# A change to a kernel

A Trainium2 kernel in Tile. Each change is traced through the code before it is run; then its result is given, and at the end why.

## The inputs

From the reference program:

~~~python
D_MODEL = 1024
BATCH = 1
SEQ = 1024
DEPTH = 2
DEC_BATCH = 8
DEC_SEQ = 1
PAST_LEN = 8192
PAGE_SIZE = 128
N_EVEN = (DEPTH + 1) // 2
N_ODD = DEPTH // 2
GLA_HEADS = 4
GLA_DK = D_MODEL // 2 // GLA_HEADS
GLA_DV = D_MODEL // GLA_HEADS
GLA_QK_WIDTH = GLA_HEADS * GLA_DK
GLA_V_WIDTH = GLA_HEADS * GLA_DV
GATE_RANK = 16
GATE_TEMP = 16.0
GLA_CHUNK = 64
SCONV_WIDTH = D_MODEL
SCONV_K = 3
CCONV_WIDTH = D_MODEL
CCONV_K = 31
RMS_EPS = 1e-6
LN_EPS = 1e-5
EVEN_SPLITS = (GLA_QK_WIDTH, GLA_QK_WIDTH, GLA_V_WIDTH, GLA_V_WIDTH, GATE_RANK,
               SCONV_WIDTH, SCONV_WIDTH, SCONV_WIDTH, SCONV_WIDTH)
EVEN_PROJ = sum(EVEN_SPLITS)
EVEN_MIX_WIDTH = GLA_V_WIDTH + SCONV_WIDTH
kernel_name = 'hybrid_gla_shortconv_conformer_decode_step'
_first_inputs = setup_inputs
_narrow_inputs = setup_inputs
~~~

The reference program's inputs, by name, type and shape:

~~~text
x_prompt: float32 [1, 1024, 1024]
x_sample: float32 [8, 1, 1024]
state_gla: float32 [1, 8, 4, 128, 256]
state_sconv: float32 [1, 8, 2, 1024]
state_cconv: float32 [1, 8, 30, 1024]
norm_g: float32 [2, 1024]
w_in_a: float32 [1, 1024, 7184]
w_gate_up: float32 [1, 16, 512]
b_gate_up: float32 [1, 512]
gla_norm_g: float32 [1, 256]
w_sconv: float32 [1, 3, 1024]
w_out_a: float32 [1, 2048, 1024]
w_in_c: float32 [1, 1024, 3072]
b_in_c: float32 [1, 3072]
w_dwconv: float32 [1, 31, 1024]
b_dwconv: float32 [1, 1024]
ln_g: float32 [1, 1024]
ln_b: float32 [1, 1024]
w_out_c: float32 [1, 1024, 1024]
b_out_c: float32 [1, 1024]
final_norm_g: float32 [1024]
~~~

## The kernel

This version passes the check below. Parts that the changes do not touch are left out, as marked.

~~~python
from contextlib import ExitStack
import concourse.bass as bass
import concourse.tile as tile
from concourse import mybir
from concourse._compat import with_exitstack
F32 = mybir.dt.float32
F32R = mybir.dt.float32r
I32 = mybir.dt.int32
AF = mybir.ActivationFunctionType
ALU = mybir.AluOpType
PSUM = bass.MemoryType.PSUM
DRAM = bass.MemoryType.DRAM
P = 128
NP = 1024
ND = 8
NT = NP + ND
CH = [(0, 384), (384, 384), (768, 264)]
KT = 8
H = 4
DV = 256
RANK = 16
RS = 80
VW = DV + RANK
PAD = 30
QS = 128.0 ** -0.5
EPS = 1e-6
LEPS = 1e-5
PAR = {}
_o = 0
for _n, _w in (("g0", 8), ("g1", 8), ("bgu", 4), ("gn", 2), ("wsc", 24), ("bic", 24), ("wdw", 248), ("bdw", 8),
               ("lng", 8), ("lnb", 8), ("boc", 8), ("fg", 8), ("eps", 4)):
    PAR[_n] = _o
    _o += _w
NPAR = _o
CONV = "dp dd pd pp dd dd pp dd".split()
HALVES = ()
DVE_PACE, POOL_PACE = (3.0, 2.69), (3.66, 2.89)
LNEXP, LOG, SILU, SIGMOID = "natural_log_exp_and_others", "natural_log", "silu_and_others", "sigmoid_and_others"
MU_ADD, VAR_ADD = (2,), (0, 1, 2)
FINAL_AT = (1, 0, 1)
HEAD_AT = (6, 3, 1)
OSQ_WAIT, STATE_AT = 4, 1
CENTER_POOL = ((1, 7), (0, 4, 5, 6), (3, 4, 6, 7))
SQ_POOL = ((0, 6), (1, 2, 5, 6, 7), (0, 1, 4, 5))
RMS_AT, RMS_WAIT, GATES_AT = 3, 7, 4
V_ACT = 2
W_AT = (3, 4)
STAGE_AT, BUILD_AT = 4, 10
STRASSEN = range(3, 15)
RING_STAGED, OWN_STAGED = 11, 16
ORDER = "hxw"
GATE_DVE = ((1, 4, 5, 7), (2,), (2, 6))
@with_exitstack
def hybrid_step(ctx, tc, xT, wv, wa, wup, woa, wic, woc, par, ident_d, mask_d, smask_d, sgla, ssc, scc,
                y_o, glap_o, scp_o, ccp_o, glas_o, scs_o, ccs_o):
    nc = tc.nc
    pe, act, dve, pool, sp = nc.tensor, nc.scalar, nc.vector, nc.gpsimd, nc.sync
    ctx.enter_context(tc.manual_schedule(engines={mybir.EngineType.Activation}))
    const = ctx.enter_context(tc.tile_pool(name="const", bufs=1))
    abig = ctx.enter_context(tc.tile_pool(name="abig", bufs=1))
    wp = ctx.enter_context(tc.tile_pool(name="wp", bufs=3))
    ring = ctx.enter_context(tc.tile_pool(name="ring", bufs=25))
    mmp = ctx.enter_context(tc.tile_pool(name="mmp", bufs=4, space=PSUM))
    gp = ctx.enter_context(tc.tile_pool(name="gp", bufs=4, space=PSUM))
    dram = ctx.enter_context(tc.tile_pool(name="dram", bufs=1, space=DRAM))
    cnt = [0]
    def nm(s):
        cnt[0] += 1
        return f"{s}{cnt[0]}"
    def T(shape, dt=F32, s="t"):
        return ring.tile(shape, dt, tag="t", name=nm(s))
    def mm_t():
        return mmp.tile([P, 512], F32, tag="mm", name=nm("mm"))
    def g_t():
        return gp.tile([P, 512], F32, tag="g", name=nm("g"))
    loaded = [None]
    def tables(name):
        if loaded[0] != name:
            act.preload_act_table_set(name)
            loaded[0] = name
    prm = const.tile([P, NPAR], F32, tag="prm", name="prm")
    ident = const.tile([P, P], F32, tag="ident", name="ident")
    mask = const.tile([P, P], I32, tag="mask", name="mask")
    wup_r = const.tile([P, 512], F32R, tag="misc", name="wup_r")[0:RS, :]
    ones_r = const.tile([P, P], F32R, tag="ones", name="ones")
    ones = ones_r.bitcast(F32)
    scp_t = const.tile([P, KT, 2], F32, tag="scp", name="scp_t")
    def pcol(n, i):
        return prm[:, PAR[n] + i:PAR[n] + i + 1]
    o_d = dram.tile([KT, P, NT], F32, tag="o_d", name="o_d")
    y_d = dram.tile([KT, P, NT], F32, tag="y_d", name="y_d")
    x1_d = dram.tile([KT, P, NT], F32, tag="x1_d", name="x1_d")
    dec_d = dram.tile([H, 3, ND, P], F32, tag="dec_d", name="dec_d")
    wh_d = dram.tile([4 * KT, P, KT * P], F32, tag="wh_d", name="wh_d")
    wl_d = dram.tile([4 * KT, P, KT * P], F32, tag="wl_d", name="wl_d")
    jobs = []
    def tick():
        for job in list(jobs):
            if job[1] > 0:
                job[1] -= 1
                continue
            try:
                job[1] = next(job[0]) or 0
            except StopIteration:
                jobs.remove(job)
    def start(gen, wait=0):
        jobs.append([gen, wait])
    def finish():
        while jobs:
            tick()
    def flat(src):
        return src.rearrange("p k c -> p (k c)")
    plan = []
    def plan_w(key, src, e, where=wp):
        plan.append((key, flat(src), src.shape[1] * src.shape[2], e, where))
    def plan_v(h, where=wp):
        for j in range(2):
            plan_w(("v", h, j), wv[h][:, j * 4:(j + 1) * 4, :], pool if h else dve, where)
    def plan_a(i):
        plan_w(("a", i), wa[i], pool)
    plan_v(0)
    plan_v(1, ring)
# ... lines 123 to 129 left out
    def blocks_of(q):
        return [(32, 16), (24, 40)][q % 2][0] + q // 2, [(32, 16), (24, 40)][q % 2][1] + q // 2
    for q in range(2 * KT):
        m0, m1 = blocks_of(q)
        if q in STRASSEN:
            for part, src in (("w0", flat(wa[m0])), ("s0", flat(wa[m1])), ("s1", None), ("w1", None)):
                plan.append(((part, q), src, KT * P, pool, wp))
        else:
            plan_a(m0)
            plan_a(m1)
    staged = [wic[j + i] for i in range(KT) for j in (8, 0)] + [wic[16 + i] for i in range(KT)] + list(
        woc[f] for f in range(KT))
    owned = list(range(RING_STAGED, RING_STAGED + OWN_STAGED))
    for f in range(KT):
        for j in (0, 1):
            plan_w(("o", f, j), woa[f, j], pool)
            if owned:
                plan.append((("stage", owned[0]), flat(staged[owned.pop(0)]), KT * P, pool, wp))
    keys = [("c", j + i) for i in range(KT) for j in (8, 0)] + [("c", 16 + i) for i in range(KT)] + [
        ("f", f) for f in range(KT)]
    for i, key in enumerate(keys):
        if i < RING_STAGED + OWN_STAGED:
            plan.append((key, i, KT * P, None, None))
        else:
            plan_w(key, staged[i], pool)
    raws, parts, used, sums_of = [], [], [0], {}
    def stage_weights():
        for i, src in enumerate(staged[:RING_STAGED]):
            r, h, l = T([P, KT * P], s="pw"), T([P, KT * P], F32R, s="ph"), T([P, KT * P], F32R, s="pl")
            sp.dma_start(out=r, in_=flat(src))
            yield 0
            act.activation(h, r, AF.Copy)
            pool.tensor_tensor(out=l, in0=r, in1=h.bitcast(F32), op=ALU.subtract)
            sp.dma_start(out=wh_d[i], in_=h.bitcast(F32))
            sp.dma_start(out=wl_d[i], in_=l.bitcast(F32))
            yield 0
    def load_ahead(i):
        while len(raws) < min(i, len(plan)):
            _, src, n, e, _ = plan[len(raws)]
            if e is None or src is None:
                raws.append(None)
                continue
            raw = wp.tile([P, 1088], F32, tag="raw", name=nm("wr"), bufs=2)
            sp.dma_start(out=raw[:, :n], in_=src)
            raws.append(raw)
    def split_ahead(i):
        while len(parts) < min(i, len(plan)):
            load_ahead(len(parts) + 2)
            key, src, n, e, where = plan[len(parts)]
            raw = raws[len(parts)]
            if key[0] == "s0":
                pair_sums(key[1])
            if key[0] in ("s0", "s1"):
                raw = sums_of[key[1]][key[0] == "s1"]
            elif key[0] == "w1":
                raw = raws[len(parts) - 2]
            if e is None:
                h = wp.tile([P, 1088], F32R, tag="wh", name=nm("wh"))
                l = wp.tile([P, 1088], F32R, tag="wl", name=nm("wl"))
                sp.dma_start(out=h[:, :n].bitcast(F32), in_=wh_d[src])
                sp.dma_start(out=l[:, :n].bitcast(F32), in_=wl_d[src])
                parts.append((h, l))
                continue
            if where is ring:
                h, l = T([P, n], F32R, s="wh"), T([P, n], F32R, s="wl")
            else:
                h = wp.tile([P, 1088], F32R, tag="wh", name=nm("wh"))
                l = wp.tile([P, 1088], F32R, tag="wl", name=nm("wl"))
            act.activation(h[:, :n], raw[:, :n], AF.Copy)
            e.tensor_tensor(out=l[:, :n], in0=raw[:, :n], in1=h[:, :n].bitcast(F32), op=ALU.subtract)
            parts.append((h, l))
            if key[0] == "stage":
                sp.dma_start(out=wh_d[key[1]], in_=h[:, :n].bitcast(F32))
                sp.dma_start(out=wl_d[key[1]], in_=l[:, :n].bitcast(F32))
    def pair_sums(q):
        if q not in sums_of:
            e0 = next(i for i, p in enumerate(plan) if p[0] == ("w0", q))
            load_ahead(e0 + 2)
            a, b = raws[e0], raws[e0 + 1]
            s0, s1 = T([P, KT * P], s="s0"), T([P, KT * P], s="s1")
            lo, hi = slice(0, 512), slice(512, 1024)
            dve.tensor_tensor(out=s0[:, lo], in0=b[:, lo], in1=b[:, hi], op=ALU.add)
            dve.tensor_tensor(out=s0[:, hi], in0=s0[:, lo], in1=a[:, lo], op=ALU.subtract)
            dve.tensor_tensor(out=s1[:, lo], in0=a[:, lo], in1=b[:, lo], op=ALU.subtract)
            dve.tensor_tensor(out=s1[:, hi], in0=a[:, hi], in1=s0[:, hi], op=ALU.subtract)
            sums_of[q] = s0, s1
    def W(*key, ahead=2):
        while plan[used[0]][0][0] == "stage":
            used[0] += 1
        i = used[0]
        assert plan[i][0] == key, (plan[i][0], key)
        used[0] += 1
        split_ahead(i + 1 + ahead)
        return parts[i]
    def new_a(s):
        return [abig.tile([P, 2 * KT, n], F32R, tag=f"A{c}", name=nm(s)) for c, (_, n) in enumerate(CH)]
    def unit(c, terms, mid=None, into=None, part=(True, True)):
        out = mm_t()[:, :CH[c][1]] if into is None else into
        seq = [(t, p) for p in ORDER for t in terms] if ORDER[0] != "k" else [(t, p) for t in terms for p in ORDER[1:]]
        for i, ((wh, wl, xh, xl), p) in enumerate(seq):
            pe.matmul(out, wl if p == "w" else wh, xl if p == "x" else xh, start=(into is None and i == 0),
                      stop=(part[1] and i == len(seq) - 1))
            if mid and i == mid[0]:
                mid[1]()
        return out
    def a_terms(w, a, c):
        h, l = w
        return [(h[:, k * P:(k + 1) * P], l[:, k * P:(k + 1) * P], a[c][:, k, :], a[c][:, KT + k, :])
                for k in range(KT)]
    def units(w, a):
        for c in range(3):
            yield c, slice(CH[c][0], CH[c][0] + CH[c][1]), unit(c, a_terms(w, a, c))
            tick()
    xk = [T([P, NT], s="x") for _ in range(KT)]
    xf = [T([P, 4, P], s="xf") for _ in range(2)]
    A = new_a("A")
    def split_x(c, k, src, lo, hi):
        act.activation(A[c][:, k, lo:hi], src, AF.Copy, scale=pcol("g0", k))
        dve.scalar_tensor_tensor(out=A[c][:, KT + k, lo:hi], in0=src, scalar=pcol("g0", k),
                                 in1=A[c][:, k, lo:hi].bitcast(F32), op0=ALU.mult, op1=ALU.subtract)
    def load_x(k, lo, hi):
        sp.dma_start(out=xk[k][:, lo:hi], in_=xT[:, k, lo:hi])
    load_ahead(1)
    sp.dma_start(out=prm, in_=par)
    for j in range(2):
        load_ahead(j + 1)
        sp.dma_start(out=xf[j], in_=xT[:, j * 4:j * 4 + 4, 0:P])
    parts_of = [(0, P, CH[0][1]), (1, 0, CH[1][1]), (2, 0, CH[2][1])]
    for c, lo, hi in parts_of:
# ... lines 259 to 266 left out
    def split_rest():
        for c, lo, hi in parts_of:
            for k in range(KT):
                split_x(c, k, xk[k][:, CH[c][0] + lo:CH[c][0] + hi], lo, hi)
                if c and k % 4 == 3:
                    yield
    sp.dma_start(out=ident, in_=ident_d)
    sp.dma_start(out=mask, in_=mask_d)
    smask = T([P, NT], s="smask")
    sp.dma_start(out=smask, in_=smask_d)
# ... lines 277 to 283 left out
    def v_proj(h):
        w, width = [W("v", h, j, ahead=2 - j if h else 1 - j) for j in range(2)], VW if h == 0 else DV
        V = [T([P, 4, DV], s="V") for _ in range(2)]
# ... lines 287 to 314 left out
    def v_dec(h, vd):
        ps = g_t()
        vT[h] = const.tile([P, 2, ND], F32, tag="vT", name=nm("vT"), bufs=3)
        for hf in range(2):
            pe.transpose(ps[:, hf * ND:(hf + 1) * ND], vd[:, hf * P:(hf + 1) * P], ident[:ND, :ND])
        act.activation(vT[h].rearrange("p a t -> p (a t)"), ps[:, 0:2 * ND], AF.Copy)
        yield
    def rstd_chain(ps, out, inv_n, eps_i):
        tables(LNEXP)
        act.activation(out, ps, AF.Ln, bias=pcol("eps", eps_i), scale=inv_n)
        act.activation(ps, ps, AF.Identity, bias=pcol("eps", 2 + eps_i), scale=-0.5 * inv_n)
        act.activation(out, out, AF.Exp, scale=-0.5)
        dve.tensor_tensor(out=ps, in0=ps, in1=out, op=ALU.mult)
        dve.tensor_tensor(out=ps, in0=ps, in1=out, op=ALU.mult)
        dve.scalar_tensor_tensor(out=out, in0=ps, scalar=1.5, in1=out, op0=ALU.add, op1=ALU.mult)
    def colsum(terms, c):
        lo, n = CH[c]
        ps = g_t()
        for i, t in enumerate(terms):
            pe.matmul(ps[:, :n], ones, t, start=(i == 0), stop=(i == len(terms) - 1))
        return ps[:, :n]
    def in_parts(t):
        h, l = T([P, NT], F32R, s="sh"), T([P, NT], F32R, s="sl")
        act.activation(h, t, AF.Copy)
        pool.tensor_tensor(out=l, in0=t, in1=h.bitcast(F32), op=ALU.subtract)
        return h, l
    def colsum_parts(hl, c):
        lo, n = CH[c]
        ps = g_t()
        for i, t in enumerate(hl):
            pe.matmul(ps[:, :n], ones_r, t[:, lo:lo + n], start=(i == 0), stop=(i == 1))
        return ps[:, :n]
# ... lines 347 to 365 left out
        for c, (lo, n) in enumerate(CH):
# ... lines 367 to 385 left out
    G = {}
    def gates(h):
        la = T([P, NT], s="la")
        tm = T([P, NT], s="tm")
        for lo, n in CH:
# ... lines 391 to 396 left out
        act.activation(tm, tm, AF.Exp, scale=-1.0)
# ... lines 398 to 404 left out
        act.activation(E1, b, AF.Exp, scale=1.0 / 16)
# ... lines 406 to 411 left out
        act.activation(E2, b, AF.Exp, scale=-1.0 / 16)
        act.activation(E3, E3, AF.Exp, scale=1.0 / 16)
        sm = const.tile([P, 32], F32, tag="sm", name=nm("sm"), bufs=2)
# ... lines 415 to 424 left out
    def kq_proj(h):
        qe, ke, kd, sm = G[h]
        for c, s, ps in units(W("a", 4 + h), A):
            dve.tensor_tensor(out=ke[:, s], in0=ps, in1=ke[:, s], op=ALU.mult)
            dve.tensor_tensor(out=kd[:, s], in0=ps, in1=kd[:, s], op=ALU.mult)
        for c, s, ps in units(W("a", h), A):
            dve.scalar_tensor_tensor(out=qe[:, s], in0=ps, scalar=QS, in1=qe[:, s], op0=ALU.mult, op1=ALU.mult)
    SG = {}
    def gla(h, V):
        qe, ke, kd, sm = G[h]
        dq = const.tile([P, 3, ND], F32, tag="dq", name=nm("dq"), bufs=2)
# ... lines 436 to 460 left out
        ps = g_t()
# ... lines 462 to 464 left out
        sp.dma_start(out=dec_d[h].rearrange("j b d -> (j b) d"), in_=dqT)
# ... lines 466 to 471 left out
        s0 = [T([P, ND, P], s="s0") for _ in range(2)]
        for hf in range(2):
            sp.dma_start(out=s0[hf], in_=sgla[h, hf])
        yield
        S = [T([P, 4, DV], s="S") for _ in range(2)]
# ... lines 477 to 491 left out
        sp.dma_start(out=glap_o[h], in_=sv(7))
        o = [T([P, NT], s="o") for _ in range(2)]
        for Q in range(2):
            for hf in range(2):
                ps = g_t()
                hs = slice(hf * P, (hf + 1) * P)
                for j in range(4):
                    p_ = Q * 4 + j
                    lo = Q * 512 + j * P
                    pe.matmul(ps[:, j * P:(j + 1) * P], V[Q][:, j, hs], scT[:, Q, j * P:(j + 1) * P],
                              start=True, stop=(p_ == 0))
                    if p_ > 0:
                        pe.matmul(ps[:, j * P:(j + 1) * P], sv(p_ - 1)[:, hs], qe[:, lo:lo + P], start=False, stop=True)
                act.activation(o[hf][:, Q * 512:(Q + 1) * 512], ps, AF.Copy)
            yield
        for hf in range(2):
            pool.tensor_tensor(out=s0[hf], in0=s0[hf], in1=abc, op=ALU.mult)
            for b in range(ND):
                dve.scalar_tensor_tensor(out=s0[hf][:, b, :], in0=kbc[:, b, :], scalar=vT[h][:, hf, b:b + 1],
                                         in1=s0[hf][:, b, :], op0=ALU.mult, op1=ALU.add)
            sp.dma_start(out=glas_o[h, hf], in_=s0[hf])
        yield
        pr = kbc
        for hf in range(2):
            pool.tensor_tensor(out=pr, in0=s0[hf], in1=qbc, op=ALU.mult)
            dve.tensor_reduce(out=o[hf][:, NP:], in_=pr, axis=mybir.AxisListType.X, op=ALU.add)
        sq = T([P, NT], s="osq")
        rso = T([P, NT], s="rso")
# ... lines 520 to 522 left out
        hl = in_parts(sq)
        yield OSQ_WAIT
        for c, (lo, n) in enumerate(CH):
            rstd_chain(colsum_parts(hl, c), rso[:, lo:lo + n], 1.0 / DV, 0)
        for hf in range(2):
            dve.scalar_tensor_tensor(out=o[hf], in0=o[hf], scalar=pcol("gn", hf), in1=rso, op0=ALU.mult, op1=ALU.mult)
            dve.tensor_tensor(out=o[hf], in0=o[hf], in1=SG[h, hf], op=ALU.mult)
            sp.dma_start(out=o_d[2 * h + hf], in_=o[hf])
    def g_proj(h):
        for hf in range(2):
            sg = T([P, NT], s="sg")
            for c, s, ps in units(W("a", 8 + 2 * h + hf), A):
                dve.tensor_tensor(out=sg[:, s], in0=ps, in1=rs[:, s], op=ALU.mult)
            tables(SILU)
            act.activation(sg, sg, AF.Silu)
            SG[h, hf] = sg
    start(split_rest())
    tick()
    start(input_rms(), RMS_AT)
    Vs = [v_proj(0)]
    start(gates(0), GATES_AT)
    Vs.append(v_proj(1))
    for h in range(H):
        kq_proj(h)
# ... lines 547 to 550 left out
        if h + 2 < H:
            Vs.append(v_proj(h + 2))
    sscs = const.tile([P, KT, 2, ND], F32, tag="ident", name="sscs")
    scs_t = const.tile([P, KT, 2, ND], F32, tag="mask", name="scs_t")
    sp.dma_start(out=sscs, in_=ssc)
    cupd = const.tile([P, 2, KT, ND], F32, tag="al", name="cupd")
    cu_t, pd = cupd[:, 0], cupd[:, 1]
    late = const.tile([P, 512], F32, tag="misc", name="late")
    cf = late[:, 0:KT * 32].rearrange("p (k r j) -> p k r j", k=KT, r=2)
    ccp_t = late[:, KT * 32:KT * (32 + PAD)].rearrange("p (k j) -> p k j", k=KT)
    def conv_state():
        for j in range(2):
            st = T([P, 4, PAD, ND], s="cst")
            pr = T([P, 4, PAD, ND], s="cpr")
            sp.dma_start(out=st, in_=scc[:, j * 4:j * 4 + 4])
            sp.dma_start(out=ccs_o[:, j * 4:j * 4 + 4, 0:PAD - 1, :], in_=st[:, :, 1:PAD, :])
            yield 1
            for i in range(4):
                w = prm[:, PAR["wdw"] + (j * 4 + i) * 31:PAR["wdw"] + (j * 4 + i) * 31 + PAD]
                pool.tensor_tensor(out=pr[:, i], in0=st[:, i], in1=w.unsqueeze(2).to_broadcast([P, PAD, ND]), op=ALU.mult)
                dve.tensor_reduce(out=pd[:, j * 4 + i, :], in_=pr[:, i].rearrange("p j b -> p b j"),
                                  axis=mybir.AxisListType.X, op=ALU.add)
                yield
        bdw = prm[:, PAR["bdw"]:PAR["bdw"] + KT]
        dve.tensor_tensor(out=pd, in0=pd, in1=bdw.unsqueeze(2).to_broadcast([P, KT, ND]), op=ALU.add)
        wd = prm[:, PAR["wdw"]:PAR["wdw"] + KT * 31].rearrange("p (k j) -> p k j", j=31)
        ev, od = wd[:, :, 0:31:2], wd[:, :, 1:30:2]
        dve.tensor_tensor(out=cf[:, :, 0, 0:15], in0=od, in1=ev[:, :, 0:15], op=ALU.subtract)
        dve.tensor_scalar(out=cf[:, :, 0, 15:16], in0=ev[:, :, 15:16], scalar1=-1.0, scalar2=None, op0=ALU.mult)
        dve.tensor_tensor(out=cf[:, :, 1, 1:16], in0=od, in1=ev[:, :, 1:16], op=ALU.subtract)
        dve.tensor_scalar(out=cf[:, :, 1, 0:1], in0=ev[:, :, 0:1], scalar1=-1.0, scalar2=None, op0=ALU.mult)
    TQ, T1 = {}, {}
    def build_t():
        n = CH[0][1]
        for k in range(4):
            a, b = T([P, 2 * n], s="xa"), T([P, 2 * n], s="xb")
            for t, kk in ((a, k), (b, k + 4)):
                sp.dma_start(out=t, in_=xT[:, kk, 0:2 * n])
                act.activation(t, t, AF.Copy, scale=pcol("g0", kk))
            ts = [T([P, 2, n], F32R, s="tq") for _ in range(3)]
            tf = T([P, 2 * n], s="tf")
            f = [tf[:, :n], tf[:, n:], b[:, :n]]
            yield
            dve.tensor_tensor(out=f[1], in0=b[:, n:], in1=a[:, n:], op=ALU.subtract)
            dve.tensor_tensor(out=a[:, n:], in0=a[:, n:], in1=a[:, :n], op=ALU.subtract)
            dve.tensor_tensor(out=f[0], in0=b[:, n:], in1=a[:, n:], op=ALU.subtract)
            dve.tensor_tensor(out=f[2], in0=b[:, :n], in1=f[0], op=ALU.subtract)
            for j in range(3):
                act.activation(ts[j][:, 0, :], f[j], AF.Copy)
                pool.tensor_tensor(out=ts[j][:, 1, :], in0=f[j], in1=ts[j][:, 0, :].bitcast(F32), op=ALU.subtract)
            for j in range(3):
                TQ[j + 2, k] = ts[j]
            T1[k] = a[:, n:]
            yield
    built = build_t()
    start(built, BUILD_AT)
    def first_pair():
        while any(job[0] is built for job in jobs):
            tick()
        for k in range(4):
            act.activation(A[1][:, k, :], T1[k], AF.Copy)
            dve.tensor_tensor(out=A[1][:, KT + k, :], in0=T1[k], in1=A[1][:, k, :].bitcast(F32), op=ALU.subtract)
    def put_back():
        lo, n = CH[1]
        for k in range(4):
            if k % 2 == 0:
                x = T([P, 2, n], s="xp")
                sp.dma_start(out=x, in_=xT[:, k:k + 2, lo:lo + n])
            split_x(1, k, x[:, k % 2], 0, n)
    def x_quarter(c, k0):
        return [(A[c][:, k0 + k, :], A[c][:, KT + k0 + k, :]) for k in range(4)]
    def product(w, half, xs):
        h, l = w
        out = mm_t()[:, :CH[0][1]]
        for i, (p, k) in enumerate((p, k) for p in ORDER for k in range(4)):
            ws = slice((half * 4 + k) * P, (half * 4 + k + 1) * P)
            pe.matmul(out, (l if p == "w" else h)[:, ws], xs[k][p == "x"], start=(i == 0), stop=(i == 11))
        tick()
        return out
    def add(out, ps, t):
        dve.tensor_tensor(out=out, in0=ps, in1=t, op=ALU.add)
    def pair_products(q, take, d0, d1, done):
        n = CH[0][1]
        e0 = used[0]
        w0 = W("w0", q)
        s0, s1 = W("s0", q, ahead=1), W("s1", q, ahead=0)
        if q == STRASSEN[0]:
            first_pair()
        u = T([P, 2, n], s="u2")
        r00, r01 = d0[0][:, d0[1]:d0[1] + n], d0[0][:, d0[1] + n:d0[1] + 2 * n]
        r10, r11 = d1[0][:, d1[1]:d1[1] + n], d1[0][:, d1[1] + n:d1[1] + 2 * n]
        tq = lambda j: [(TQ[j, k][:, 0, :], TQ[j, k][:, 1, :]) for k in range(4)]
        act.activation(u[:, 0], product(w0, 0, x_quarter(0, 0)), AF.Copy)
        take(0, 2, unit(2, a_terms(w0, A, 2)))
        add(r00, product(w0, 1, x_quarter(0, 4)), u[:, 0])
        w1 = W("w1", q, ahead=0)
        add(u[:, 1], product(s0, 1, tq(2)), u[:, 0])
        p5 = product(s0, 0, x_quarter(1, 0))
        add(r01, p5, u[:, 1])
        split_ahead(e0 + 5)
        add(r10, product(s1, 0, tq(3)), u[:, 1])
        add(r11, p5, r10)
        take(1, 2, unit(2, a_terms(w1, A, 2)))
        add(r10, product(w1, 1, tq(4)), r10)
        done(1, slice(0, 2 * n))
        if q + 1 in STRASSEN:
            pair_sums(q + 1)
        add(r01, product(s1, 1, x_quarter(1, 4)), r01)
        done(0, slice(0, 2 * n))
    def pair_units(q, take, *_):
        for m, j in enumerate(blocks_of(q)):
            i = used[0]
            left = next((k for k, p in enumerate(plan[i + 1:]) if p[0][0] == "w0"), 9)
            for c, s, ps in units(W("a", j, ahead=min(2, left)), A):
                take(m, c, ps)
    Bm = []
    def gated_parts(k, src=None):
        if src is None:
            src = T([P, NT], s="yl")
            sp.dma_start(out=src, in_=y_d[k])
        bh = T([P, NT], F32R, s="bh")
        bl = T([P, NT], F32R, s="bl")
        act.activation(bh, src, AF.Copy)
        (pool, dve)[k % 2].tensor_tensor(out=bl, in0=src, in1=bh.bitcast(F32), op=ALU.subtract)
        Bm.append((bh, bl))
    def all_parts():
        for k in range(KT - 1):
            gated_parts(k)
            yield
    for i in range(KT):
        cs = T([P, NT], s="cs")
        ch = T([P, 2 + NT], s="ch")
        pool.memset(ch[:, 0:2], 0.0)
        cuts = [slice(lo, lo + n) for lo, n in CH]
        def take_ch(m, c, ps):
            s = cuts[c]
            if m:
                dve.tensor_tensor(out=ch[:, s.start + 2:s.stop + 2], in0=ps, in1=cs[:, s], op=ALU.mult)
            else:
                dve.tensor_tensor(out=cs[:, s], in0=ps, in1=rs2[:, s], op=ALU.mult)
        def done_ch(m, s):
            if m == 0:
                dve.tensor_tensor(out=cs[:, s], in0=cs[:, s], in1=rs2[:, s], op=ALU.mult)
                d = ch[:, s.start + 2:s.stop + 2]
                dve.tensor_tensor(out=d, in0=d, in1=cs[:, s], op=ALU.mult)
        def take_gz(m, c, ps):
            s = cuts[c]
            dve.tensor_tensor(out=(gt, zs)[m][:, s], in0=ps, in1=rs[:, s], op=ALU.mult)
        def done_gz(m, s):
            t = (gt, zs)[m]
            dve.tensor_tensor(out=t[:, s], in0=t[:, s], in1=rs[:, s], op=ALU.mult)
        q = 2 * i
        (pair_products if q in STRASSEN else pair_units)(q, take_ch, (cs, 0), (ch, 2), done_ch)
        w3 = [pcol("wsc", i * 3 + j) for j in range(3)]
        y = cs
        act.activation(y[:, :NP], ch[:, 0:NP], AF.Copy, scale=w3[0])
        for j in (1, 2):
            dve.scalar_tensor_tensor(out=y[:, :NP], in0=ch[:, j:j + NP], scalar=w3[j], in1=y[:, :NP],
                                     op0=ALU.mult, op1=ALU.add)
        act.activation(y[:, NP:], sscs[:, i, 0, :], AF.Copy, scale=w3[0])
        dve.scalar_tensor_tensor(out=y[:, NP:], in0=sscs[:, i, 1, :], scalar=w3[1], in1=y[:, NP:],
                                 op0=ALU.mult, op1=ALU.add)
        dve.scalar_tensor_tensor(out=y[:, NP:], in0=ch[:, NP + 2:], scalar=w3[2], in1=y[:, NP:],
                                 op0=ALU.mult, op1=ALU.add)
        pool.tensor_copy(scp_t[:, i, :], ch[:, NP:NP + 2])
        pool.tensor_copy(scs_t[:, i, 0, :], sscs[:, i, 1, :])
        pool.tensor_copy(scs_t[:, i, 1, :], ch[:, NP + 2:])
        gt = T([P, NT], s="gt")
        zs = T([P, NT], s="zs")
        if i == KT - 1:
            put_back()
            start(all_parts(), 1)
        (pair_products if q + 1 in STRASSEN else pair_units)(q + 1, take_gz, (gt, 0), (zs, 0), done_gz)
        tables(SILU)
        act.activation(zs, zs, AF.Silu)
        pool.tensor_tensor(out=y, in0=y, in1=gt, op=ALU.mult)
        pool.tensor_tensor(out=y, in0=y, in1=zs, op=ALU.mult)
        if i < KT - 1:
            sp.dma_start(out=y_d[i], in_=y)
    sp.dma_start(out=scp_o, in_=scp_t)
    sp.dma_start(out=scs_o, in_=scs_t)
    finish()
    gated_parts(KT - 1, y)
    O = new_a("O")
    for c, (lo, n) in enumerate(CH):
        for j in range(4):
            t = T([P, 2, 384], s="ol")
            sp.dma_start(out=t[:, :, :n], in_=o_d[2 * j:2 * j + 2, :, lo:lo + n].rearrange("k p n -> p k n"))
            act.activation(O[c][:, 2 * j:2 * j + 2, :], t[:, :, :n], AF.Copy)
            dve.tensor_tensor(out=O[c][:, KT + 2 * j:KT + 2 * j + 2, :], in0=t[:, :, :n],
                              in1=O[c][:, 2 * j:2 * j + 2, :].bitcast(F32), op=ALU.subtract)
    x1 = []
    ss1 = T([P, NT], s="ss1")
    X = []
    def x1_stat(c):
        lo, n = CH[c]
        rstd_chain(colsum([ss1[:, lo:lo + n]], c), ss1[:, lo:lo + n], 1.0 / 1024, 0)
    def x1_norm(c):
        lo, n = CH[c]
        s = slice(lo, lo + n)
        for k in range(KT):
            dve.scalar_tensor_tensor(out=x1[k][:, s], in0=x1[k][:, s], scalar=pcol("g1", k), in1=ss1[:, s],
                                     op0=ALU.mult, op1=ALU.mult)
            act.activation(X[c][:, k, :], x1[k][:, s], AF.Copy)
            (dve, pool)[k % 2].tensor_tensor(out=X[c][:, KT + k, :], in0=x1[k][:, s], in1=X[c][:, k, :].bitcast(F32),
                                             op=ALU.subtract)
    start(conv_state(), STATE_AT)
    start(stage_weights(), STAGE_AT)
    def y_terms(w, c):
        s = slice(CH[c][0], CH[c][0] + CH[c][1])
        return [(w[0][:, k * P:(k + 1) * P], w[1][:, k * P:(k + 1) * P], Bm[k][0][:, s], Bm[k][1][:, s])
                for k in range(KT)]
    for f in range(KT):
        xt = T([P, NT], s="x1")
        sp.dma_start(out=xt, in_=xT[:, f, :])
        x1.append(xt)
        last = f == KT - 1
        wo = W("o", f, 0)
        sums = [None] * 3
        if not last:
            for c in range(3):
                sums[c] = unit(c, a_terms(wo, O, c), part=(True, False))
                tick()
        wy = W("o", f, 1, ahead=1 if last else 2)
        for c, (lo, n) in enumerate(CH):
            s = slice(lo, lo + n)
            if last:
                ps = unit(c, y_terms(wy, c) + a_terms(wo, O, c), (20, lambda c=c: x1_stat(c - 1)) if c else None)
            else:
                ps = unit(c, y_terms(wy, c), into=sums[c])
                tick()
            dve.tensor_tensor(out=xt[:, s], in0=ps, in1=xt[:, s], op=ALU.add)
            if f == 0:
# ... lines 784 to 788 left out
            if last:
                sp.dma_start(out=x1_d[f][:, s], in_=xt[:, s])
                if c == 1:
                    finish()
                    X = new_a("X")
                    x1_norm(0)
                elif c == 2:
                    x1_norm(1)
        if not last:
            sp.dma_start(out=x1_d[f], in_=xt)
    tt = [None] * KT
    bg = {dve: [], pool: []}
    def taps(i):
        wd = prm[:, PAR["wdw"] + i * 31:PAR["wdw"] + (i + 1) * 31]
        return lambda j: wd[:, 2 * j:2 * j + 1], lambda r, j: cf[:, i, r, j:j + 1]
    cms, ready = {}, set()
    def conv_sum(e, i, u, lo, hi):
        n = hi - lo
        ev, _ = taps(i)
# ... lines 808 to 810 left out
        e.tensor_tensor(out=us, in0=u[:, 0, lo:hi + 15], in1=u[:, 1, lo:hi + 15], op=ALU.add)
        yield (0.65, 1.2)[e is pool] * n / 512
        if e is dve:
            acc = g_t()[:, :n]
            act.activation(acc, us[:, 0:n], AF.Identity, scale=ev(0), bias=pcol("bdw", i))
# ... lines 816 to 827 left out
    def joined(e, i, lo):
        other = dve if e is pool else pool
        while (i, lo) not in ready:
            drain(other, 0.1)
        return cms[i, lo]
    def conv_diff(e, i, u, lo, hi):
        n = hi - lo
        _, df = taps(i)
# ... lines 836 to 862 left out
    sums = {}
# ... lines 864 to 876 left out
    def drain(e, budget, half=1):
        q = bg[e]
        while q and budget > 0 and q[0][1] <= half:
            try:
                budget -= next(q[0][0])
            except StopIteration:
                q.pop(0)
    def background(c, z=0):
        drain(dve, CH[c][1] / 384 * DVE_PACE[z])
        drain(pool, CH[c][1] / 384 * POOL_PACE[z])
    def conv(i, u):
        cuts = ((0, 256), (256, 512)) if i in HALVES else ((0, 512),)
        for h, (lo, hi) in enumerate(cuts):
            for fn, e in ((conv_sum, CONV[i][0]), (conv_diff, CONV[i][1])):
                e = pool if e == "p" else dve
                bg[e].append((fn(e, i, u, lo, hi), h))
    def perm(t, lo, hi):
        return t[:, :, lo:hi].rearrange("p r m -> p m r")
    def pairs(t):
        return t.rearrange("p (m r) -> p m r", r=2)
    for i in range(KT):
        sg = T([P, NT], s="sig")
        for c, s, ps in units(W("c", 8 + i), X):
# ... lines 900 to 907 left out
        for c, s, ps in units(W("c", i), X):
# ... lines 909 to 921 left out
    sp.dma_start(out=ccp_o, in_=ccp_t)
    sp.dma_start(out=ccs_o[:, :, PAD - 1, :], in_=cu_t)
    ZS = [None] * KT
    M = [None] * 3
    mean, var = {}, {}
    def ln_mu(c):
        lo, n = CH[c]
        ts = [t[1][:, lo:lo + n] for t in sums.values()]
        if c in MU_ADD:
            dve.tensor_tensor(out=ts[0], in0=ts[0], in1=ts[1], op=ALU.add)
            ts = ts[:1]
        mu = colsum(ts, c)
        mean[c] = T([P, 384], s="nmu")[:, :n]
        act.activation(mean[c], mu, AF.Copy, scale=-1.0 / 1024)
    def ln_center(c):
        lo, n = CH[c]
# ... lines 938 to 950 left out
    def ln_var(c):
        vs = [var[c][:, 0], var[c][:, 1]]
        if c in VAR_ADD:
            dve.tensor_tensor(out=vs[0], in0=vs[0], in1=vs[1], op=ALU.add)
            vs = vs[:1]
        rstd_chain(colsum(vs, c), mean[c], 1.0 / 1024, 1)
    def ln_act(c):
        s = slice(CH[c][0], CH[c][0] + CH[c][1])
        tables(SILU)
        for k in range(KT):
            dve.tensor_tensor(out=tt[k][:, s], in0=tt[k][:, s], in1=mean[c], op=ALU.mult)
            act.activation(tt[k][:, s], tt[k][:, s], AF.Silu, scale=pcol("lng", k), bias=pcol("lnb", k))
            if k < KT - 2:
                ln_gate(c, k)
    def ln_gate(c, k):
        s = slice(CH[c][0], CH[c][0] + CH[c][1])
        (dve if k in GATE_DVE[c] else pool).tensor_tensor(out=tt[k][:, s], in0=tt[k][:, s], in1=ZS[k][:, s], op=ALU.mult)
    def ln_split(c):
        ln_gate(c, KT - 2)
        ln_gate(c, KT - 1)
        lo, n = CH[c]
        s = slice(lo, lo + n)
        M[c] = abig.tile([P, 2 * KT, n], F32R, tag=f"A{c}", name=nm("M"))
        for k in range(KT):
            act.activation(M[c][:, k, :], tt[k][:, s], AF.Copy)
            dve.tensor_tensor(out=M[c][:, KT + k, :], in0=tt[k][:, s], in1=M[c][:, k, :].bitcast(F32),
                              op=ALU.subtract)
    def splits():
        split_ahead(len(parts) + 1)
    def conv_end(half):
        for _ in range(2):
            drain(dve, 1e9, half)
            drain(pool, 1e9, half)
    after = {('z', 4, 2): [(conv_end, 1)],
# ... lines 985 to 994 left out
             ('f', 2, 0): [(ln_split, 2)]}
    def hooks(*key):
        for fn, *args in after.pop(key, ()):
            fn(*args)
# ... lines 999 to 1002 left out
        for c, (lo, n) in enumerate(CH):
# ... lines 1004 to 1011 left out
    FP = (1, 5, 6)
    sqs = {}
    def out_c(c, f, w):
        lo, n = CH[c]
        s = slice(lo, lo + n)
        xt = x2[f]
        ps = unit(c, a_terms(w, M, c))
# ... lines 1019 to 1030 left out
    def final(c):
        lo, n = CH[c]
# ... lines 1033 to 1037 left out
        Y = abig.tile([P, KT, n], F32, tag=f"A{max(c - 1, 0)}", name=nm("Y")) if c else None
# ... lines 1039 to 1067 left out
_OUTS = [(P, KT, NT), (H, P, DV), (P, KT, 2), (P, KT, PAD), (H, 2, P, ND, P), (P, KT, 2, ND), (P, KT, PAD, ND)]
OUT_NAMES = [f"out_{i}_dram" for i in range(len(_OUTS))]
def _layout(inp):
    import numpy as np
    def cols(a):
        return a.reshape(-1, P).T
    x = np.concatenate([inp["x_prompt"][0], inp["x_sample"][:, 0]], axis=0)
    xT = x.T.reshape(KT, P, NT).transpose(1, 0, 2)
    def blocks(w):
        kk, n = w.shape
        return w.reshape(kk // P, P, n // P, P).transpose(2, 1, 0, 3)
    w = inp["w_in_a"][0]
    q, k, v, g, al, hb, gb, gc, zb = np.split(w, np.cumsum([512, 512, 1024, 1024, 16, 1024, 1024, 1024])[:8], axis=1)
    wa = np.concatenate([blocks(t) for t in (q, k, g, hb, gb, gc, zb)], axis=0)
# ... lines 1082 to 1085 left out
    eps = np.tile(np.array([[EPS, LEPS, -0.5 * EPS, -0.5 * LEPS]], np.float32), (P, 1))
# ... lines 1087 to 1098 left out
        np.eye(P, dtype=np.float32), mask, smask, inp["state_gla"][0].reshape(ND, H, P, 2, P).transpose(1, 3, 4, 0, 2),
# ... lines 1100 to 1102 left out
def kernel(**inputs):
# ... lines 1104 to 1108 left out
    for i, a in enumerate(_layout({k: np.asarray(v) for k, v in inputs.items()})):
# ... lines 1110 to 1112 left out
        args.append(nc.dram_tensor(name, a.shape, mybir.dt.from_np(a.dtype), kind="ExternalInput").ap())
    args = [args[0], args[1:1 + H], *args[1 + H:]]
    for n, shape in zip(OUT_NAMES, _OUTS):
        args.append(nc.dram_tensor(n, shape, F32, kind="ExternalOutput").ap())
# ... lines 1117 to 1129 left out
~~~

## The check

Each version is built for the chip and then run in the instruction-level simulator with its race detector on. The run must end, and the outputs must be finite and agree with the reference within bounds. A version can fail by a data race, a semaphore race, a deadlock, NaN or inf, wrong values, a read of memory that it has not written, or a refusal by the build. The simulator fills memory that was never written with NaN and refuses most reads of bytes that still belong to an earlier tile. Tile gives a tile its slot at its first write; tiles of one tag take their slots in the order in which the code first writes them, while other ready work may be reordered; a deadlock over slots is found when the kernel is built.

## Change 1, to the kernel above

~~~diff
--- before.py
+++ after.py
@@ -45,9 +45,9 @@
 RMS_AT, RMS_WAIT, GATES_AT = 3, 7, 4
 V_ACT = 2
 W_AT = (3, 4)
-STAGE_AT, BUILD_AT = 4, 10
+STAGE_AT, BUILD_AT = (12, 7), 6
 STRASSEN = range(3, 15)
-RING_STAGED, OWN_STAGED = 11, 16
+EARLY, STAGED = 9, 24
 ORDER = "hxw"
 GATE_DVE = ((1, 4, 5, 7), (2,), (2, 6))
 @with_exitstack
@@ -87,12 +87,11 @@
     scp_t = const.tile([P, KT, 2], F32, tag="scp", name="scp_t")
     def pcol(n, i):
         return prm[:, PAR[n] + i:PAR[n] + i + 1]
-    o_d = dram.tile([KT, P, NT], F32, tag="o_d", name="o_d")
-    y_d = dram.tile([KT, P, NT], F32, tag="y_d", name="y_d")
+    o_d = [dram.tile([P, 2 * KT, n], F32, tag=f"o_d{c}", name=f"o_d{c}") for c, (_, n) in enumerate(CH)]
+    y_d = dram.tile([KT - 1, 2, P, NT], F32, tag="y_d", name="y_d")
     x1_d = dram.tile([KT, P, NT], F32, tag="x1_d", name="x1_d")
     dec_d = dram.tile([H, 3, ND, P], F32, tag="dec_d", name="dec_d")
-    wh_d = dram.tile([4 * KT, P, KT * P], F32, tag="wh_d", name="wh_d")
-    wl_d = dram.tile([4 * KT, P, KT * P], F32, tag="wl_d", name="wl_d")
+    wl_d = dram.tile([STAGED, P, KT * P], F32, tag="wl_d", name="wl_d")
     jobs = []
     def tick():
         for job in list(jobs):
@@ -132,41 +131,38 @@
     for q in range(2 * KT):
         m0, m1 = blocks_of(q)
         if q in STRASSEN:
-            for part, src in (("w0", flat(wa[m0])), ("s0", flat(wa[m1])), ("s1", None), ("w1", None)):
-                plan.append(((part, q), src, KT * P, pool, wp))
+            for part, src, e in (("w0", flat(wa[m0]), dve), ("s0", flat(wa[m1]), pool), ("s1", None, pool),
+                                 ("w1", None, dve)):
+                plan.append(((part, q), src, KT * P, e, wp))
         else:
             plan_a(m0)
             plan_a(m1)
     staged = [wic[j + i] for i in range(KT) for j in (8, 0)] + [wic[16 + i] for i in range(KT)] + list(
         woc[f] for f in range(KT))
-    owned = list(range(RING_STAGED, RING_STAGED + OWN_STAGED))
     for f in range(KT):
-        for j in (0, 1):
+        for j in (1, 0) if f == 0 else (0, 1):
             plan_w(("o", f, j), woa[f, j], pool)
-            if owned:
-                plan.append((("stage", owned[0]), flat(staged[owned.pop(0)]), KT * P, pool, wp))
     keys = [("c", j + i) for i in range(KT) for j in (8, 0)] + [("c", 16 + i) for i in range(KT)] + [
         ("f", f) for f in range(KT)]
     for i, key in enumerate(keys):
-        if i < RING_STAGED + OWN_STAGED:
-            plan.append((key, i, KT * P, None, None))
+        if i < STAGED:
+            plan.append((key, flat(staged[i]), KT * P, i, wp))
         else:
             plan_w(key, staged[i], pool)
     raws, parts, used, sums_of = [], [], [0], {}
-    def stage_weights():
-        for i, src in enumerate(staged[:RING_STAGED]):
-            r, h, l = T([P, KT * P], s="pw"), T([P, KT * P], F32R, s="ph"), T([P, KT * P], F32R, s="pl")
-            sp.dma_start(out=r, in_=flat(src))
+    def stage_weights(lo, hi):
+        for i in range(lo, hi):
+            r, h = T([P, KT * P], s="pw"), T([P, KT * P], F32R, s="ph")
+            sp.dma_start(out=r, in_=flat(staged[i]))
             yield 0
             act.activation(h, r, AF.Copy)
-            pool.tensor_tensor(out=l, in0=r, in1=h.bitcast(F32), op=ALU.subtract)
-            sp.dma_start(out=wh_d[i], in_=h.bitcast(F32))
-            sp.dma_start(out=wl_d[i], in_=l.bitcast(F32))
+            dve.tensor_tensor(out=r, in0=r, in1=h.bitcast(F32), op=ALU.subtract)
+            sp.dma_start(out=wl_d[i], in_=r)
             yield 0
     def load_ahead(i):
         while len(raws) < min(i, len(plan)):
             _, src, n, e, _ = plan[len(raws)]
-            if e is None or src is None:
+            if src is None:
                 raws.append(None)
                 continue
             raw = wp.tile([P, 1088], F32, tag="raw", name=nm("wr"), bufs=2)
@@ -183,24 +179,17 @@
                 raw = sums_of[key[1]][key[0] == "s1"]
             elif key[0] == "w1":
                 raw = raws[len(parts) - 2]
-            if e is None:
-                h = wp.tile([P, 1088], F32R, tag="wh", name=nm("wh"))
-                l = wp.tile([P, 1088], F32R, tag="wl", name=nm("wl"))
-                sp.dma_start(out=h[:, :n].bitcast(F32), in_=wh_d[src])
-                sp.dma_start(out=l[:, :n].bitcast(F32), in_=wl_d[src])
-                parts.append((h, l))
-                continue
             if where is ring:
                 h, l = T([P, n], F32R, s="wh"), T([P, n], F32R, s="wl")
             else:
                 h = wp.tile([P, 1088], F32R, tag="wh", name=nm("wh"))
                 l = wp.tile([P, 1088], F32R, tag="wl", name=nm("wl"))
             act.activation(h[:, :n], raw[:, :n], AF.Copy)
-            e.tensor_tensor(out=l[:, :n], in0=raw[:, :n], in1=h[:, :n].bitcast(F32), op=ALU.subtract)
+            if isinstance(e, int):
+                sp.dma_start(out=l[:, :n].bitcast(F32), in_=wl_d[e])
+            else:
+                e.tensor_tensor(out=l[:, :n], in0=raw[:, :n], in1=h[:, :n].bitcast(F32), op=ALU.subtract)
             parts.append((h, l))
-            if key[0] == "stage":
-                sp.dma_start(out=wh_d[key[1]], in_=h[:, :n].bitcast(F32))
-                sp.dma_start(out=wl_d[key[1]], in_=l[:, :n].bitcast(F32))
     def pair_sums(q):
         if q not in sums_of:
             e0 = next(i for i, p in enumerate(plan) if p[0] == ("w0", q))
@@ -214,8 +203,6 @@
             dve.tensor_tensor(out=s1[:, hi], in0=a[:, hi], in1=s0[:, hi], op=ALU.subtract)
             sums_of[q] = s0, s1
     def W(*key, ahead=2):
-        while plan[used[0]][0][0] == "stage":
-            used[0] += 1
         i = used[0]
         assert plan[i][0] == key, (plan[i][0], key)
         used[0] += 1
@@ -236,8 +223,8 @@
         h, l = w
         return [(h[:, k * P:(k + 1) * P], l[:, k * P:(k + 1) * P], a[c][:, k, :], a[c][:, KT + k, :])
                 for k in range(KT)]
-    def units(w, a):
-        for c in range(3):
+    def units(w, a, cs=(0, 1, 2)):
+        for c in cs:
             yield c, slice(CH[c][0], CH[c][0] + CH[c][1]), unit(c, a_terms(w, a, c))
             tick()
     xk = [T([P, NT], s="x") for _ in range(KT)]
@@ -527,7 +514,12 @@
         for hf in range(2):
             dve.scalar_tensor_tensor(out=o[hf], in0=o[hf], scalar=pcol("gn", hf), in1=rso, op0=ALU.mult, op1=ALU.mult)
             dve.tensor_tensor(out=o[hf], in0=o[hf], in1=SG[h, hf], op=ALU.mult)
-            sp.dma_start(out=o_d[2 * h + hf], in_=o[hf])
+            high = SG[h, hf].bitcast(F32R)
+            act.activation(high, o[hf], AF.Copy)
+            pool.tensor_tensor(out=o[hf], in0=o[hf], in1=SG[h, hf], op=ALU.subtract)
+            for c, (lo, n) in enumerate(CH):
+                sp.dma_start(out=o_d[c][:, 2 * h + hf, :], in_=SG[h, hf][:, lo:lo + n])
+                sp.dma_start(out=o_d[c][:, KT + 2 * h + hf, :], in_=o[hf][:, lo:lo + n])
     def g_proj(h):
         for hf in range(2):
             sg = T([P, NT], s="sg")
@@ -553,6 +545,15 @@
     sscs = const.tile([P, KT, 2, ND], F32, tag="ident", name="sscs")
     scs_t = const.tile([P, KT, 2, ND], F32, tag="mask", name="scs_t")
     sp.dma_start(out=sscs, in_=ssc)
+    wsc = prm[:, PAR["wsc"]:PAR["wsc"] + 3 * KT].rearrange("p (k j) -> p k j", j=3)
+    def old_taps():
+        pool.tensor_copy(scs_t[:, :, 0, :], sscs[:, :, 1, :])
+        for j in range(2):
+            pool.tensor_tensor(out=sscs[:, :, j, :], in0=sscs[:, :, j, :],
+                               in1=wsc[:, :, j:j + 1].to_broadcast([P, KT, ND]), op=ALU.mult)
+        pool.tensor_tensor(out=sscs[:, :, 0, :], in0=sscs[:, :, 0, :], in1=sscs[:, :, 1, :], op=ALU.add)
+        yield
+    start(old_taps(), 3)
     cupd = const.tile([P, 2, KT, ND], F32, tag="al", name="cupd")
     cu_t, pd = cupd[:, 0], cupd[:, 1]
     late = const.tile([P, 512], F32, tag="misc", name="late")
@@ -602,6 +603,7 @@
                 TQ[j + 2, k] = ts[j]
             T1[k] = a[:, n:]
             yield
+    start(stage_weights(0, EARLY), STAGE_AT[0])
     built = build_t()
     start(built, BUILD_AT)
     def first_pair():
@@ -634,8 +636,6 @@
         e0 = used[0]
         w0 = W("w0", q)
         s0, s1 = W("s0", q, ahead=1), W("s1", q, ahead=0)
-        if q == STRASSEN[0]:
-            first_pair()
         u = T([P, 2, n], s="u2")
         r00, r01 = d0[0][:, d0[1]:d0[1] + n], d0[0][:, d0[1] + n:d0[1] + 2 * n]
         r10, r11 = d1[0][:, d1[1]:d1[1] + n], d1[0][:, d1[1] + n:d1[1] + 2 * n]
@@ -660,23 +660,18 @@
     def pair_units(q, take, *_):
         for m, j in enumerate(blocks_of(q)):
             i = used[0]
-            left = next((k for k, p in enumerate(plan[i + 1:]) if p[0][0] == "w0"), 9)
-            for c, s, ps in units(W("a", j, ahead=min(2, left)), A):
+            left = next((k for k, p in enumerate(plan[i + 1:]) if p[0][0] == "s0"), 9)
+            for c, s, ps in units(W("a", j, ahead=min(2, left)), A, (0, 2, 1) if q == 2 * KT - 1 else (0, 1, 2)):
                 take(m, c, ps)
+                if q + 1 == STRASSEN[0] and m and c == 1:
+                    pair_sums(q + 1)
+                    first_pair()
     Bm = []
-    def gated_parts(k, src=None):
-        if src is None:
-            src = T([P, NT], s="yl")
-            sp.dma_start(out=src, in_=y_d[k])
-        bh = T([P, NT], F32R, s="bh")
-        bl = T([P, NT], F32R, s="bl")
-        act.activation(bh, src, AF.Copy)
-        (pool, dve)[k % 2].tensor_tensor(out=bl, in0=src, in1=bh.bitcast(F32), op=ALU.subtract)
-        Bm.append((bh, bl))
     def all_parts():
         for k in range(KT - 1):
-            gated_parts(k)
-            yield
+            Bm.append([T([P, NT], F32R, s="b") for _ in range(2)])
+            for j in range(2):
+                sp.dma_start(out=Bm[k][j].bitcast(F32), in_=y_d[k, j])
     for i in range(KT):
         cs = T([P, NT], s="cs")
         ch = T([P, 2 + NT], s="ch")
@@ -703,42 +698,45 @@
         (pair_products if q in STRASSEN else pair_units)(q, take_ch, (cs, 0), (ch, 2), done_ch)
         w3 = [pcol("wsc", i * 3 + j) for j in range(3)]
         y = cs
-        act.activation(y[:, :NP], ch[:, 0:NP], AF.Copy, scale=w3[0])
-        for j in (1, 2):
-            dve.scalar_tensor_tensor(out=y[:, :NP], in0=ch[:, j:j + NP], scalar=w3[j], in1=y[:, :NP],
-                                     op0=ALU.mult, op1=ALU.add)
-        act.activation(y[:, NP:], sscs[:, i, 0, :], AF.Copy, scale=w3[0])
-        dve.scalar_tensor_tensor(out=y[:, NP:], in0=sscs[:, i, 1, :], scalar=w3[1], in1=y[:, NP:],
-                                 op0=ALU.mult, op1=ALU.add)
-        dve.scalar_tensor_tensor(out=y[:, NP:], in0=ch[:, NP + 2:], scalar=w3[2], in1=y[:, NP:],
-                                 op0=ALU.mult, op1=ALU.add)
-        pool.tensor_copy(scp_t[:, i, :], ch[:, NP:NP + 2])
-        pool.tensor_copy(scs_t[:, i, 0, :], sscs[:, i, 1, :])
-        pool.tensor_copy(scs_t[:, i, 1, :], ch[:, NP + 2:])
+        def conv3(i, y, ch, w3):
+            act.activation(y[:, :NP], ch[:, 0:NP], AF.Copy, scale=w3[0])
+            act.activation(y[:, NP:], sscs[:, i, 0, :], AF.Copy)
+            pool.tensor_copy(scp_t[:, i, :], ch[:, NP:NP + 2])
+            pool.tensor_copy(scs_t[:, i, 1, :], ch[:, NP + 2:])
+            yield 1
+            for j, n in ((1, NP), (2, NT)):
+                dve.scalar_tensor_tensor(out=y[:, :n], in0=ch[:, j:j + n], scalar=w3[j], in1=y[:, :n],
+                                         op0=ALU.mult, op1=ALU.add)
+                yield 1
+        start(conv3(i, y, ch, w3))
         gt = T([P, NT], s="gt")
         zs = T([P, NT], s="zs")
         if i == KT - 1:
             put_back()
-            start(all_parts(), 1)
+            all_parts()
         (pair_products if q + 1 in STRASSEN else pair_units)(q + 1, take_gz, (gt, 0), (zs, 0), done_gz)
         tables(SILU)
         act.activation(zs, zs, AF.Silu)
         pool.tensor_tensor(out=y, in0=y, in1=gt, op=ALU.mult)
         pool.tensor_tensor(out=y, in0=y, in1=zs, op=ALU.mult)
         if i < KT - 1:
-            sp.dma_start(out=y_d[i], in_=y)
+            high = gt.bitcast(F32R)
+            act.activation(high, y, AF.Copy)
+            pool.tensor_tensor(out=y, in0=y, in1=gt, op=ALU.subtract)
+            sp.dma_start(out=y_d[i, 0], in_=gt)
+            sp.dma_start(out=y_d[i, 1], in_=y)
     sp.dma_start(out=scp_o, in_=scp_t)
     sp.dma_start(out=scs_o, in_=scs_t)
     finish()
-    gated_parts(KT - 1, y)
+    Bm.append([T([P, NT], F32R, s="b") for _ in range(2)])
+    for lo, n in CH:
+        s = slice(lo, lo + n)
+        act.activation(Bm[-1][0][:, s], y[:, s], AF.Copy)
+        dve.tensor_tensor(out=Bm[-1][1][:, s], in0=y[:, s], in1=Bm[-1][0][:, s].bitcast(F32), op=ALU.subtract)
     O = new_a("O")
-    for c, (lo, n) in enumerate(CH):
+    for c in (0, 2, 1):
         for j in range(4):
-            t = T([P, 2, 384], s="ol")
-            sp.dma_start(out=t[:, :, :n], in_=o_d[2 * j:2 * j + 2, :, lo:lo + n].rearrange("k p n -> p k n"))
-            act.activation(O[c][:, 2 * j:2 * j + 2, :], t[:, :, :n], AF.Copy)
-            dve.tensor_tensor(out=O[c][:, KT + 2 * j:KT + 2 * j + 2, :], in0=t[:, :, :n],
-                              in1=O[c][:, 2 * j:2 * j + 2, :].bitcast(F32), op=ALU.subtract)
+            sp.dma_start(out=O[c][:, j * 4:j * 4 + 4, :].bitcast(F32), in_=o_d[c][:, j * 4:j * 4 + 4, :])
     x1 = []
     ss1 = T([P, NT], s="ss1")
     X = []
@@ -755,7 +753,7 @@
             (dve, pool)[k % 2].tensor_tensor(out=X[c][:, KT + k, :], in0=x1[k][:, s], in1=X[c][:, k, :].bitcast(F32),
                                              op=ALU.subtract)
     start(conv_state(), STATE_AT)
-    start(stage_weights(), STAGE_AT)
+    start(stage_weights(EARLY, STAGED), STAGE_AT[1])
     def y_terms(w, c):
         s = slice(CH[c][0], CH[c][0] + CH[c][1])
         return [(w[0][:, k * P:(k + 1) * P], w[1][:, k * P:(k + 1) * P], Bm[k][0][:, s], Bm[k][1][:, s])
@@ -765,19 +763,27 @@
         sp.dma_start(out=xt, in_=xT[:, f, :])
         x1.append(xt)
         last = f == KT - 1
-        wo = W("o", f, 0)
         sums = [None] * 3
-        if not last:
-            for c in range(3):
-                sums[c] = unit(c, a_terms(wo, O, c), part=(True, False))
-                tick()
-        wy = W("o", f, 1, ahead=1 if last else 2)
-        for c, (lo, n) in enumerate(CH):
+        if f == 0:
+            wy, wo = W("o", f, 1), W("o", f, 0, ahead=1)
+            for ks in (slice(0, KT - 1), slice(KT - 1, KT)):
+                for c in (0, 2, 1):
+                    sums[c] = unit(c, y_terms(wy, c)[ks], into=sums[c], part=(True, False))
+                    tick()
+        else:
+            wo = W("o", f, 0)
+            if not last:
+                for c in range(3):
+                    sums[c] = unit(c, a_terms(wo, O, c), part=(True, False))
+                    tick()
+            wy = W("o", f, 1, ahead=1 if last else 2)
+        for c in (0, 2, 1) if f == 0 else range(3):
+            lo, n = CH[c]
             s = slice(lo, lo + n)
             if last:
                 ps = unit(c, y_terms(wy, c) + a_terms(wo, O, c), (20, lambda c=c: x1_stat(c - 1)) if c else None)
             else:
-                ps = unit(c, y_terms(wy, c), into=sums[c])
+                ps = unit(c, y_terms(wy, c) if f else a_terms(wo, O, c), into=sums[c])
                 tick()
             dve.tensor_tensor(out=xt[:, s], in0=ps, in1=xt[:, s], op=ALU.add)
             if f == 0:
~~~

### Trace

1. Hunks in diff order.
   - Constants: build wait goes 10 to 6, and staging splits into `EARLY`=9 and `STAGED`=24.
   - DRAM: `o_d` becomes three tiles `[P,16,n]`, `y_d` becomes `[7,2,P,NT]`, `wh_d` goes, and `wl_d` has 24 rows.
   - Plan: w0/w1 subtract on `dve`, the "stage" entries go, f=0 takes o1 before o0, and the first 24 "c" entries carry an int.
   - `stage_weights` uses two ring tiles and writes only `wl_d`. `split_ahead` fetches `l` by DMA.
   - `units` gains a chunk order.
   - `gla` writes high parts over `SG` and low parts over `o`.
   - `old_taps` and `conv3` are jobs.
   - `first_pair` moves into q=2.
   - `all_parts` loads 14 ring tiles. `O` is loaded straight by DMA.
   - f=0 accumulates y terms first.

2. Plan and `W` order. At f=0 the plan holds ("o",0,1), ("o",0,0), and the calls are `W("o", f, 1), W("o", f, 0, ahead=1)`, so the assert holds. With first index i, after `split_ahead(i+3)` the three `wh` slots hold i, i+1, i+2, and the second call asks for i+3 again. f=1 makes i+3 and i+4 after f=0's matmuls are issued. Without stage entries, `used` and `plan` stay aligned, so dropping the skip loop is sound.

3. Does the changed `left` overfill slots before q=3? At q=2, m=0, the following plan is a, w0, s0, so left=2 and the slots hold m0, m1, w0. Splitting w0 loads raw e0+1 beside raw e0, filling both raw slots. At m=1 left=1, so nothing new is split. `pair_sums(3)` then finds both raws live. `W("w0")` splits s0 and s1 into the slots of m0 and m1. Splitting w1 loads raw e0+4 into a's slot, while `raws[len(parts) - 2]` is b, still held. This closes.

4. `first_pair` overwrites `A[1][:, 0:4]` and its low parts after q=2's last chunk-1 unit. The remaining unit reads A[2]. Build runs at ticks 7 to 14 and stops at 15, while this call comes after tick 16, so `T1` and `TQ` exist. `put_back` still restores before q=15.

5. Staged weights. `stage_weights(0, 9)` and `(9, 24)` cover rows 0..23, exactly the int entries. Early items load at tick 13+2j and finish at 14+2j, ending at tick 30. Late items load at 8+2j, and item 14 is processed at tick 37. f=0 gives 9 ticks and f=1..6 give 6 each, 45 in all. The first c entry is split at `W("o", 7, 0)` with ahead 2, so every write is issued earlier and the Tile DRAM dependency orders it. `h` is recomputed by the same Copy from the same source, so h and l still match.

6. Is an unrounded low part harmful? `r`, `o[hf]` and `y` now hold fp32 residuals that reach F32R tiles through `.bitcast(F32)` DMAs. Any operand rounding acts on a residual that is already small, so its effect is far below the high part. The Trainium skill does not say how F32R rounds. The DMA through a bitcast is the form already used for `h` and `l`.

7. `gla` tail. `dve` multiplies o by SG, then `act` writes `high` over SG, then `pool` subtracts SG from o. These are tile dependencies in program order. High goes to 2h+hf and low to KT+2h+hf, filling all 16 columns. O is loaded in four groups of four, matching `a_terms` indices k and KT+k. `finish()` precedes the loads.

8. Does `conv3` finish before y is used? Tick 1 runs the first part, tick 2 counts down, tick 3 handles j=1, tick 4 counts down, and tick 5 handles j=2. `pair_units` gives 6 ticks and `pair_products` 7. For j=2, n=NT reads `ch[:, 2:1034]` of a 1034-wide tile, in bounds. The decode columns start from `sscs[:, i, 0, :]`, now w0·s0+w1·s1, and gain w2·ch, the old formula. Arguments are passed in, so rebinding `y` or `ch` does not matter.

9. `old_taps` waits 3 and runs at tick 4, while the first `conv3` runs at tick 7. It copies row 1 to `scs_t` before scaling it. `wsc[:, :, j:j+1]` is [P,8,1], broadcast to [P,8,8], and all of it is SBUF, legal for `pool`. `scs_t` reuses the mask slot two ticks sooner than before. The last mask read in `gla` lies in left-out lines, so only that timing is unseen.

10. `y_d`. For i<7, gt is consumed by the pool multiply before `act` overwrites it. Both parts are stored. `all_parts` is not a generator now, since its `yield` is gone, so calling it runs it. It reads k=0..6, all issued. Bm[7] is made in three slices covering NT before `new_a("O")`.

11. Ring of 25, counting `rs` and `rs2` as two tiles (their allocation is left out).
    - Tick 14: TQ 12, a 4, b and tf 2, rs 2, cs/ch 2, stage 2, total 24.
    - End of q=3: TQ 12, rs 2, sums 2+2, cs/ch/gt/zs 4, u 1, stage 2, total 25.
    - q=15: Bm 14, xp 2, rs 1 (`rs2` is last read in q=14), four work tiles, total 21.
    - f=5, ticks 34 to 37: Bm 16, ss1 1, x1 6, r/h 2, total 25. Item 14 is processed at tick 37, before that f's statistics, so any temporary follows the instructions that free r and h.
    - f=7: Bm 16, ss1 1, x1 8, total 25, as before.

    Overlap of `gla(3)` with the earlier build depends on left-out lines. Its tail of about seven tiles at ticks 8 to 10 stays near 23.

12. PSUM at f=0. Three `mm` tiles are held of four. The first slice starts with `into` None, giving start=True. The second slice adds with `start` false, and `a_terms` closes with stop=True. Each group has its own bank, so under the Trainium skill's "PSUM — Partial Sum Buffer" page no other `first_mm` clears its bits. Order (0,2,1) matches the O loads and the q=15 units, and each chunk index appears once.

13. Weighing. No definite fault was found. The riskiest access is the ring allocation at exactly 25 around the staging jobs, closed by `yield 0` processing each r/h pair on the next tick ahead of new tiles. Next is the early mask reuse, resting on unseen lines. A deadlock over slots would be the likeliest failure; the forecast is that the version passes.

Verdict before the run: it passes the check (chance of passing: 80 in 100).

### Result

The version passed the check. It also gave the right result on a Trainium2 chip.

## Why change 1 passed

A near version deadlocked:

~~~text
DeadlockException: Deadlock detected!
Tile wr915_8172 (needed by I-8173, InstDMACopy from kernel.py::169) is waiting for a slot of tag 'raw' of pool 'wp' (bufs=2); all of that tag's slots are held by wr898_7986, wr908_8076.
Tile ph903_8018 (needed by I-8045, InstActivation from kernel.py::158) is waiting for a slot of tag 't' of pool 'ring' (bufs=25); all of that tag's slots are held by b751_6584, b752_6585, b753_6588, b754_6589, b755_6592, b756_6593, b757_6596, b758_6597, b759_6600, b760_6601, b761_6604, b762_6605, b763_6608, b764_6609, b780_6797, b781_6798, pw902_8017, ss1785_6820, x1786_6821, x1799_7005, x1821_7216, x1840_7408, x1859_7600, x1878_7792, x1897_7984.
[cut]
~~~

From that version to this one:

~~~diff
--- before.py
+++ after.py
@@ -48,5 +48,5 @@
 STAGE_AT, BUILD_AT = (12, 7), 6
 STRASSEN = range(3, 15)
-EARLY, STAGED = 6, 24
+EARLY, STAGED = 9, 24
 ORDER = "hxw"
 GATE_DVE = ((1, 4, 5, 7), (2,), (2, 6))
~~~

The tightest place is the `ring` pool, 25 slots, during the output projection. `Bm` holds 16 tiles, `ss1` one, and every `xt` appended to `x1` stays. Each `stage_weights` item needs two more, `r` and `h`.

With `EARLY, STAGED = 9, 24` the late job has 15 items. It loads item j at tick 8+2j and processes it at 9+2j, so the last ends at tick 37. f=0 gives nine ticks and f=1..6 give six each, so f=5 covers ticks 34 to 39: 16+1+6+2 = 25. The staging is over before f=6 adds a seventh `xt`, and f=7 again holds 16+1+8 = 25.

With `EARLY` at 6 there are 18 late items. Item 16 loads at tick 40, inside f=6: 16+1+7+2 = 26. The message lists 16 `b` tiles, `ss1785_6820`, seven `x1` tiles and `pw902_8017`, with `ph903_8018` waiting. The `x1` tiles are needed later, so they cannot free a slot for `h`. The wait on `raw` by `wr915_8172` is likely a consequence.

The rule comes from the message and Tile's slot rule: a first write needs a free slot of its tag. In the kernel before the change the same pool was protected by `RING_STAGED` 11, with later weights split through `wp`.

The trace in hindsight. Step 11 decided it: 25 tiles at f=5, with the last item processed at tick 37. Recounted, both hold. Its line for the end of q=3 counts too many: the `s0` and `s1` tiles that `pair_sums` made for q=3 are last read when `W("w0", q)` splits the s0 and s1 parts, so only the two made for q=4 are held there and that sum is at most 23, not 25. The error is on the safe side.

Step 13 is false where it says the allocation is "closed by `yield 0` processing each r/h pair on the next tick". The near version has the same `yield 0` and deadlocks. What closes it is the length of the late job, 24-9 = 15 items, ended before f=6.

The result settles the early reuse of the mask slot and the overlap of `gla(3)` with the build for this version; both rested on left-out lines. The count for `rs` and `rs2` also did. The chip run supports the right result with the residuals of step 6.

To carry over. When a change moves work into a background job that takes slots of a shared tag, count the ticks to the job's last item and add up the slots held there, including tiles that accumulate per loop trip.
